# A change to a kernel

A Trainium2 kernel in raw Bass. Each change is traced through the code before it is run; then its result is given, and at the end why.

## The inputs

From the reference program:

~~~python
D_MODEL = 1024
BATCH = 1
SEQ = 256
DEPTH = 1
DEC_BATCH = 1
DEC_SEQ = 1024
PAST_LEN = 512
GRID_W = 64
HEAD_DIM = 128
N_HEADS = D_MODEL // HEAD_DIM
N_KV_HEADS = N_HEADS // 4
Q_BLOCK = 128
ROPE_THETA = 10000.0
ATTN_W = N_HEADS * HEAD_DIM
KV_W = N_KV_HEADS * HEAD_DIM
POOL_WINDOWS = (2, 4, 8, 16)
POOL_GROUPS = len(POOL_WINDOWS)
POOL_W = D_MODEL // 2
POOL_GC = POOL_W // POOL_GROUPS
IN_W = ATTN_W + 2 * KV_W + POOL_W + 2 * D_MODEL
N_EXP_GROUPS = 4
EXP_PER_GROUP = 4
N_EXPERTS = N_EXP_GROUPS * EXP_PER_GROUP
TOP_K = 2
D_EXPERT = 256
EPS = 1e-6
kernel_name = "hybrid_diffusion_prefix_gqa_pool_hiermoe_step"
_drawn_inputs = setup_inputs
def setup_inputs(seed: int = 0) -> dict:
    key = jax.random.key(seed)
    ks = jax.random.split(key, 26)
    f32 = jnp.float32
    nrm = lambda k, shape, s: jax.random.normal(k, shape, f32) * s
    return {
        'x_prompt': nrm(ks[0], (BATCH, SEQ, D_MODEL), 1.0),
        'x_sample': nrm(ks[1], (DEC_BATCH, DEC_SEQ, D_MODEL), 1.0),
        'cache_k': nrm(ks[2], (DEC_BATCH, DEPTH, PAST_LEN, N_KV_HEADS, HEAD_DIM), 1.0),
        'cache_v': nrm(ks[3], (DEC_BATCH, DEPTH, PAST_LEN, N_KV_HEADS, HEAD_DIM), 1.0),
        'c': nrm(ks[4], (DEC_BATCH, D_MODEL), 1.0),
        'c_ctx': nrm(ks[5], (D_MODEL,), 1.0),
        'norm1_g': 1.0 + nrm(ks[6], (DEPTH, D_MODEL), 0.02),
        'norm2_g': 1.0 + nrm(ks[7], (DEPTH, D_MODEL), 0.02),
        'w_ada': nrm(ks[8], (DEPTH, D_MODEL, 6 * D_MODEL), 0.5 * D_MODEL ** -0.5),
        'b_ada': nrm(ks[9], (DEPTH, 6 * D_MODEL), 0.02),
        'w_in': nrm(ks[10], (DEPTH, D_MODEL, IN_W), D_MODEL ** -0.5),
        'q_norm_g': 1.0 + nrm(ks[11], (DEPTH, HEAD_DIM), 0.02),
        'k_norm_g': 1.0 + nrm(ks[12], (DEPTH, HEAD_DIM), 0.02),
        'w_pool': nrm(ks[13], (DEPTH, POOL_GROUPS, POOL_GC, POOL_GC), POOL_GC ** -0.5),
        'pool_scale': 1.0 + nrm(ks[14], (DEPTH, POOL_W), 0.02),
        'w_branch_a': nrm(ks[15], (DEPTH, ATTN_W, D_MODEL), ATTN_W ** -0.5),
        'w_branch_b': nrm(ks[16], (DEPTH, POOL_W, D_MODEL), POOL_W ** -0.5),
        'w_out': nrm(ks[17], (DEPTH, D_MODEL, D_MODEL), D_MODEL ** -0.5),
        'w_router_group': nrm(ks[18], (DEPTH, D_MODEL, N_EXP_GROUPS), D_MODEL ** -0.5),
        'w_router_expert': nrm(ks[19], (DEPTH, D_MODEL, N_EXPERTS), D_MODEL ** -0.5),
        'w_exp_gate': nrm(ks[20], (DEPTH, N_EXPERTS, D_MODEL, D_EXPERT), D_MODEL ** -0.5),
        'w_exp_up': nrm(ks[21], (DEPTH, N_EXPERTS, D_MODEL, D_EXPERT), D_MODEL ** -0.5),
        'w_exp_down': nrm(ks[22], (DEPTH, N_EXPERTS, D_EXPERT, D_MODEL), D_EXPERT ** -0.5),
        'final_norm_g': 1.0 + nrm(ks[23], (D_MODEL,), 0.02),
    }
def setup_inputs(seed=0):
    import zlib
    import numpy as np
    out = dict(_drawn_inputs(seed))
    spreads = {}
    factors = {'cache_k': 8.0,
     'cache_v': 8.0,
     'norm1_g': 2.887,
     'norm2_g': 5.567,
     'q_norm_g': 8.0,
     'k_norm_g': 3.092,
     'pool_scale': 8.0,
     'final_norm_g': 2.902}
    for name, (base, spread) in spreads.items():
        noise = np.random.default_rng([zlib.crc32(name.encode()), seed]).standard_normal(out[name].shape)
        drawn = base * np.exp(spread * noise) if base else spread * noise
        out[name] = __import__('jax').numpy.asarray(drawn.astype(out[name].dtype))
    for name, factor in factors.items():
        out[name] = (out[name] * factor).astype(out[name].dtype)
    return out
~~~

## The kernel

This version passes the check below. Parts that the changes do not touch are left out, as marked.

~~~python
from collections import namedtuple
from contextlib import ExitStack
import numpy as np
import concourse.bass as bass
from concourse import mybir
ALU = mybir.AluOpType
ACT = mybir.ActivationFunctionType
AX = mybir.AxisListType
F32 = mybir.dt.float32
F32R = mybir.dt.float32r
I32 = mybir.dt.int32
P = 128
D = 1024
CTX, LAT, PAST = 256, 1024, 512
TOK = CTX + LAT
TILES = TOK // P
# ... lines 17 to 23 left out
EG, EPG, NE, FE = 4, 4, 16, 256
# ... lines 25 to 36 left out
HOME, T = 2, 108
# ... lines 38 to 40 left out
SPARE = max(min(k * -(-(TOK - HOME * T) // T), (2 * TOK - (HOME * T - T + 1) * k) // T) for k in range(1, NE + 1))
SLOTS = HOMES + SPARE
# ... lines 43 to 46 left out
    def step(self, ins):
        ins.then_inc(self.sem, 1)
        self.n += 1
        self.eng.wait_ge(self.sem, self.extra + self.n)
# ... lines 51 to 55 left out
def build(nc, io, last_block=99):
    with ExitStack() as ctx:
# ... lines 58 to 66 left out
        RA, RHL, RKV, RW, RS, RC = 0, 40 * KB, 120 * KB, 176 * KB, 200 * KB, 205 * KB
        psum = ctx.enter_context(nc.psum_tensor("psum", [P, 4096], F32))
# ... lines 69 to 73 left out
        ident = small("ident", [P, P])
# ... lines 75 to 83 left out
        ssq = small("ssq", [P, TILES])
        rstd = small("rstd", [P, TILES])
        rt = small("rt", [P, TILES])
# ... lines 87 to 119 left out
        sq = [at(f"sq{j}", [P, TOK], F32, RKV + (40 + 5 * j) * KB) for j in range(2)]
# ... lines 121 to 145 left out
        def pass_wait(pool):
            pool.sem_inc(passed, 1)
# ... lines 148 to 161 left out
        with nc.Block() as block:
            @block.sync
            def _(sp):
                sp.dma_start(cc[:], io["cvec"]).then_inc(s["c_in"], 16)
                for t in range(TILES):
                    sp.dma_start(xt[:, t, :], io["x"][t]).then_inc(x_in[t], 16)
                    if t == 0:
                        sp.dma_start(ident[:], io["ident"]).then_inc(s["consts"], 16)
# ... lines 170 to 177 left out
                def load_w(n):
                    sp.wait_ge(s["w_lo1"], n)
                    sp.dma_start(w_raw[:], io["w_in"][bass.ds(n, 1)].rearrange("o p k n -> p (o k) n")).then_inc(s["w_in0"], 16)
                def load_ada(n, j):
# ... lines 182 to 185 left out
                    sp.dma_start(ada[j][:], io["w_ada"][bass.ds(2 * n + j, 1)].rearrange("o p k n -> p (o k) n")).then_inc(s[f"ada_in{j}"], 16)
# ... lines 187 to 199 left out
                def store_gate(i, j):
                    sp.wait_ge(s[f"gate_r{j}"], i + 1)
                    sp.dma_start(io["gates"][bass.ds(2 * i + j, 1)].rearrange("o p n -> p (o n)"), gst[j][:]).then_inc(s[f"gate_st{j}"], 16)
# ... lines 203 to 211 left out
                for c in range(4):
                    sp.wait_ge(s["py_out"], 3 * (c + 1))
                    sp.dma_start(io["poolT"][c], sq[c % 2][:]).then_inc(s["py_st"], 16)
# ... lines 215 to 421 left out
            def _(act):
# ... lines 423 to 429 left out
                for t in range(TILES):
# ... lines 431 to 433 left out
                    nc.scalar.activation(sq_junk[:], xt[:, t, :], ACT.Square, accum_out=ssq[:, t:t + 1]).then_inc(s["x_ss"], 1)
                    if t % 2:
                        act.wait_ge(s["x_ss"], t + 1)
                        h = slice(t - 1, t + 1)
                        nc.scalar.activation(rstd[:, h], ssq[:, h], ACT.Sqrt, bias=eps[:], scale=1.0 / D).then_inc(s["x_sq"], 1)
# ... lines 439 to 443 left out
                def split(n, j):
                    act.wait_ge(s["w_in0"], 16 * (n + 1))
                    act.wait_ge(s[f"mm{j}"], n)
                    nc.scalar.copy(w_hi[j][:], w_raw[:, :, j * P:(j + 1) * P]).then_inc(s[f"w_hi{j}"], 1)
# ... lines 448 to 452 left out
                for n in range(XP_PAIRS):
                    for j in range(2):
# ... lines 455 to 463 left out
                        act.sem_inc(s[f"ps_free{j}"], 1)
                with act.Fori(0, GATE_PAIRS) as i:
                    for j in range(2):
# ... lines 467 to 470 left out
                        act.sem_inc(s[f"ps_free{j}"], 1)
# ... lines 472 to 480 left out
                def square(n, j):
# ... lines 482 to 486 left out
                    nc.scalar.activation(sq[j][:], psum[:, par_sets[j]:par_sets[j] + TOK], ACT.Square).then_inc(s[f"sq_r{j}"], 1)
# ... lines 488 to 509 left out
                def v_rows(j):
# ... lines 511 to 516 left out
                    act.sem_inc(s[f"ps_free{j}"], 1)
# ... lines 518 to 520 left out
                def short_exp(z):
                    act.wait_ge(s["s_neg_max"], z + 1)
                    act.wait_ge(s["s_turned"], 2 * z)
                    for g in range(GRP):
                        nc.scalar.activation(sprob[:, g, :], psum[:, AUX[0] + CTX * g:AUX[0] + CTX * (g + 1)], ACT.Exp,
                                             bias=short_nmax[:, g:g + 1], scale=SCALE, accum_out=short_sum[:, g:g + 1]).then_inc(s["s_exped"], 1)
# ... lines 527 to 567 left out
            def _(pool):
                def split(n, j):
                    pool.wait_ge(s[f"w_hi{j}"], n + 1)
                    nc.gpsimd.tensor_tensor(w_lo[j][:], w_raw[:, :, j * P:(j + 1) * P], w_hi[j][:], ALU.subtract).then_inc(s[f"w_lo{j}"], 1)
# ... lines 572 to 611 left out
            def _(dve):
# ... lines 613 to 621 left out
                dve.sem_inc(s["eps_r"], 1)
# ... lines 623 to 629 left out
                dve.sem_inc(s["c_silu"], 1)
# ... lines 631 to 645 left out
                def first_mods(i):
# ... lines 647 to 649 left out
                    dve.sem_inc(s["fa_mods"], 1)
# ... lines 651 to 664 left out
                for t in range(0, TILES, 2):
# ... lines 666 to 669 left out
                    for u in (t, t + 1):
                        nc.vector.tensor_scalar(xt[:, u, :], xt[:, u, :], rstd[:, u:u + 1], None, ALU.mult).then_inc(s["x_scaled"], 1)
# ... lines 672 to 695 left out
                def loop_mods(n, j):
                    dve.wait_ge(s["ada_turn"], 2 * (n - 4) + j + 1)
                    own.step(turned_mods(bass.ds(4 * n + 2 * j, 2)))
                    dve.sem_inc(s[f"mods_r{j}"], 1)
# ... lines 700 to 705 left out
                dve.sem_inc(s["ada_rows1"], 1)
                dve.sem_inc(s["mods_r1"], 1)
                for c in range(4):
# ... lines 709 to 725 left out
                    dve.sem_inc(s["xp_used"], 1)
# ... lines 727 to 729 left out
                    dve.sem_inc(s["d_done"], 1)
# ... lines 731 to 740 left out
                dve.sem_inc(s["mods_b"], 1)
                def norm_rope(n, j, dst_all, dst_parts):
# ... lines 743 to 746 left out
                    dve.sem_inc(s["rt_r"], 1)
# ... lines 748 to 751 left out
                    dve.sem_inc(s[f"ps_free{j}"], 1)
                    dve.sem_inc(s["rs_used"], 1)
                    dve.sem_inc(s["q_raw"], 1)
# ... lines 755 to 757 left out
                    dve.sem_inc(s["q_sin"], 1)
                    dve.wait_ge(s["q_cos"], 2 * n + j + 1)
                    own.step(nc.vector.tensor_tensor(dst_parts(0, P), dst_parts(0, P), rtmp[:], ALU.add))
# ... lines 761 to 764 left out
                with dve.Fori(0, Q_PAIRS) as i:
                    own.enter(i, 24)
                    for j in range(2):
                        h = bass.ds(2 * i + j, 1)
                        norm_rope(i, j, qT[:, h, :].rearrange("p o n -> p (o n)"),
                                  lambda a, b: qT[a:b, h, CTX:TOK].rearrange("p o n -> p (o n)"))
                        dve.sem_inc(s["q_fin"], 1)
                    own.leave(Q_PAIRS)
                for j in range(2):
                    norm_rope(4, j, kraw[j][:], lambda a, b: kraw[j][a:b, CTX:TOK])
                    dve.sem_inc(s["k_fin"], 1)
# ... lines 776 to 814 left out
        pool_raw = [at(f"pool_raw{k}", [P, TOK], F32, o) for k, o in enumerate((RS, RW + 16 * KB, RHL + 10 * KB, RHL + 15 * KB))]
# ... lines 816 to 824 left out
        wo_hi = [at(f"wo_hi{k}", [P, D], F32R, RKV + 4 * k * KB) for k in range(KC)]
        WO_AT = [RKV + (32 + 4 * k) * KB for k in range(6)] + [RW, RW + 4 * KB]
        wo_raw = [at(f"wo_raw{k}", [P, D], F32, WO_AT[k]) for k in range(KC)]
        wo_lo = [at(f"wo_lo{k}", [P, D], F32R, WO_AT[k]) for k in range(KC)]
        mh = [at(f"mh{j}", [P, KC, P], F32R, A_AT[j]) for j in range(2)]
        ml = [at(f"ml{j}", [P, KC, P], F32R, A_AT[j] + 4 * KB) for j in range(2)]
        x1 = at("x1", [P, TILES, D], F32, RHL)
        gt1_row, m2_row, sh2_row = ([at(f"{n}{q}", [P, KC, P], F32, RHL + (o + 4 * q) * KB) for q in range(2)]
                                    for n, o in (("gt1_row", 40), ("m2_row", 48), ("sh2_row", 56)))
        h2 = [at(f"h2_{j}", [P, D], F32, RHL + (64 + 4 * j) * KB) for j in range(2)]
# ... lines 835 to 843 left out
        for n in ("b_hi b_lo a_hi a_lo wo_hi wo_lo at_hi at_lo pl_hi pl_lo rows_ps rows_r rows_st mmB mmA b_out a_out a_in0 a_in1 ga_in merged last "
                  "mh ml mmO o_gated o_x1 sq rt turned x1T logit cst_ps consts wr w_scaled casts h2 h2_st0 h2_st1").split():
# ... lines 846 to 852 left out
        row_in = {(n, q): loaded[2 * i + q] for i, n in enumerate(("m2", "sh2", "gt1")) for q in range(2)}
# ... lines 854 to 868 left out
        for n in ("q_hi_r q_lo_r scored neg_max exped turned0 turned1 turned2 t_hi0 t_hi1 t_hi2 t_lo0 t_lo1 t_lo2 "
                  "pv_unit pv_out dve_c fill zero v_hi v_lo inv spread row").split():
            s["a_" + n] = sem("b2_" + n)
        for n in "gate0 gate1 st".split():
# ... lines 873 to 883 left out
        def over_units(eng, prologue, step, epilogue, own=None, per=0, merge_weights=lambda: None):
# ... lines 885 to 924 left out
        past = routed("past", [P, SPARE, NE])
        owner = routed("owner", [P, SPARE])
# ... lines 927 to 942 left out
        ids = kept("ids", [P, SLOTS], I32)
        wrow = kept("wrow", [P, SPARE], I32)
        n_spare = kept("n_spare", [P, 1], I32)
        out_ids = kept("out_ids", [P, SLOTS], I32)
# ... lines 947 to 954 left out
        for n in "g_max e_sum e_dif e_w mask ranks onehot ids_ps weights_ps x_row dve_c".split():
# ... lines 956 to 959 left out
        dn_hi = [at(f"dn_hi{q}", [P, 2, D], F32R, RKV + (32 + 8 * q) * KB) for q in range(2)]
        dn_raw = [at(f"dn_raw{q}", [P, 2, D], F32, RKV + (48 + 8 * q) * KB) for q in range(2)]
        dn_lo = [at(f"dn_lo{q}", [P, 2, D], F32R, RKV + (48 + 8 * q) * KB) for q in range(2)]
        xg = [at(f"xg{j}", [P, D], F32, RA + (32 + 4 * j) * KB) for j in range(2)]
        xT = [at(f"xT{q}", [P, KC, 4 * T], F32R, (RW + 8 * KB, RHL + 60 * KB)[q]) for q in range(2)]
        yst = [at(f"yst{j}", [P, D], F32, RHL + (40 + 4 * j) * KB) for j in range(2)]
# ... lines 966 to 972 left out
        x_row = [kept(f"x_row{j}", [P, 1], I32) for j in range(2)]
        y_row = [kept(f"y_row{j}", [P, 1], I32) for j in range(2)]
        w_gu = io["w_gu"].rearrange("(e p) (c k n) -> e p c k n", p=P, k=KC, n=2 * P)
        w_dn = io["w_dn"].rearrange("(e p) (k n) -> e p k n", p=P, n=D)
# ... lines 977 to 982 left out
        for n in ("pool_c xg0 xg1 turned x_hi x_lo gu_in00 gu_in01 gu_in10 gu_in11 dn_in0 dn_in1 gu_hi gu_lo dn_hi dn_lo "
                  "gu gu_x gu_s prod sig hid hid_hi hid_lo down y y_st0 y_st1").split():
            s["e_" + n] = sem("b5_" + n)
        for n in "rows final all".split():
            s["f_" + n] = sem("b6_" + n)
        for n in "pool_c in turned xT gu sig hid_s hid hid_turned hidT down y y_st".split():
# ... lines 989 to 991 left out
        def over_experts(eng, step, own=None, per=0):
# ... lines 993 to 1003 left out
        def later(e, n):
            return not isinstance(e, int) or e >= n
        def more(e, n):
            return not isinstance(e, int) or e + n < NE
        LG, SHIFT, RANKS, COUNTS, IDS, WEIGHTS = 3072, 3584, 0, 512, 1024, 1536
        TURN = 2048
        def if_spare(eng, body):
            n = eng.value_load(n_spare[0:1, 0:1], min_val=0, max_val=SPARE)
# ... lines 1012 to 1020 stand in the diff
            def _(sp):
                for q in range(2):
                    sp.dma_start(wb_raw[q][:], io["w_merge_b"][q]).then_inc(b_in[q], 16)
                for j in range(2):
                    sp.wait_ge(s[f"c_gate{j}"], 1)
# ... lines 1026 to 1031 left out
                for t in range(TILES + 2):
                    sp.dma_start(io["y_sum"][t * P:(t + 1) * P, :], stage[:, 0:D]).then_inc(s["a_fill"], 16)
# ... lines 1034 to 1058 left out
                def load_x(t):
                    sp.dma_start(x1[:, t, :], io["x"][t]).then_inc(landed[t], 16)
                def load_row(name, dst, q):
                    sp.dma_start(dst[q][:], row_of(name, q)).then_inc(row_in[name, q], 16)
                def store_h2(t):
                    sp.wait_ge(s["m_h2"], t + 1)
                    sp.dma_start(io["h2d"][t * P:(t + 1) * P, :], h2[t % 2][:]).then_inc(s[f"m_h2_st{t % 2}"], 16)
# ... lines 1066 to 1120 left out
                def load_gu(e, q, c):
                    sp.wait_ge(s["e_gu"], 2 * e + c - 3)
                    sp.dma_start(gu_raw[q][:, c], w_gu[bass.ds(e, 1), :, c].rearrange("o p k n -> p (o k) n")).then_inc(s[f"e_gu_in{q}{c}"], 16)
                def load_dn(e, q):
                    sp.wait_ge(s["e_down"], 2 * e - 2)
                    sp.dma_start(dn_raw[q][:], w_dn[bass.ds(e, 1)].rearrange("o p k n -> p (o k) n")).then_inc(s[f"e_dn_in{q}"], 16)
                def step(e, q):
                    if more(e, 2):
                        load_gu(e + 2, q, 0)
                        load_gu(e + 2, q, 1)
                    if later(e, 1) and more(e, 1):
                        load_dn(e + 1, 1 - q)
# ... lines 1133 to 1139 left out
                sp.dma_start(final_g[:], io["final_g"].broadcast_to([P, D])).then_inc(s["f_final"], 16)
# ... lines 1141 to 1143 left out
                for t in range(TILES):
                    sp.wait_ge(s["f_normed"], t + 1)
                    sp.dma_start(io["y"][t * P:(t + 1) * P, :], x1[:, t, :]).then_inc(s["f_st"], 16)
                sp.wait_ge(s["f_st"], 16 * TILES)
            @block.gpsimd
            def _(pool):
                def split(x, w=None):
                    if not isinstance(x.u, int) or x.u > 1:
                        pool.wait_ge(s["a_scored"], 12 * x.u - 12)
                    if w:
                        pool.wait_ge(s["a_t_lo1"], uses(w, 1) + 1)
                    q = qT[:, x.kv * GRP:(x.kv + 1) * GRP, bass.ds(x.tok, P)]
                    pass_wait(pool)
                    nc.gpsimd.tensor_copy(q_hi[x.par][:], q).then_inc(s["a_q_hi_r"], 1)
                    pool.wait_ge(s["a_q_hi_r"], x.u + 1)
                    if w:
                        pool.wait_ge(s["a_t_lo1"], uses(w, 2) + 1)
                    pass_wait(pool)
                    nc.gpsimd.tensor_tensor(q_lo[x.par][:], q, q_hi[x.par][:], ALU.subtract).then_inc(s["a_q_lo_r"], 1)
                def step(w, x, n, second=False):
                    if n is not None:
                        split(n, w)
                def merge_weights():
                    nc.gpsimd.memset(stage[:, 0:D], 0.0).then_inc(s["a_zero"], 1)
                pool.wait_ge(s["a_q_hi_r"], 1)
                pool.wait_ge(s["a_q_lo_r"], 1)
                over_units(pool, lambda: split(units[1]), step, lambda x: None, merge_weights=merge_weights)
                for j in range(2):
                    pool.wait_ge(s[f"m_h2_st{j}"], 8 * TILES)
                for j in range(2):
                    pool.wait_ge(s["r_x_row"], j + 1)
                    pass_wait(pool)
                    nc.gpsimd.indirect_dma_start(xg[j][0:T, :], None, io["h2d"], bass.IndirectOffsetOnAxis(x_row[j][0:T, :], 0)).then_inc(s[f"e_xg{j}"], 16)
                own = Tally(pool, s["e_pool_c"])
# ... lines 1178 to 1186 stand in the diff
                    pass_wait(pool)
                    nc.gpsimd.indirect_dma_start(io["y_sum"], bass.IndirectOffsetOnAxis(y_row[r][0:T, :], 0), yst[r][0:T, :], None,
                                                 compute_op=ALU.add).then_inc(s[f"e_y_st{r}"], 16)
                def step(e, q):
                    if more(e, 2):
                        load_x(e + 2, 0)
                        load_x(e + 2, 1)
                    if later(e, 1):
                        add_y(e - 1, 0)
                        add_y(e - 1, 1)
# ... lines 1197 to 1205 left out
                def body():
                    with pool.Fori(0, SPARE) as i:
                        own.enter(i, 3)
                        pass_wait(pool)
                        own.step(nc.gpsimd.tensor_copy(x_row[0][0:T, :], ids[0:T, bass.ds(i + HOMES, 1)]))
                        own.step(nc.gpsimd.tensor_copy(x_row[1][:], wrow[:, bass.ds(i, 1)]))
                        for dst, rows, index in ((xg[0][0:T, :], io["h2d"], x_row[0][0:T, :]),
                                                 (gu_raw[0][:].rearrange("p c k n -> p (c k n)"), io["w_gu"], x_row[1][:]),
                                                 (dn_raw[0][:].rearrange("p k n -> p (k n)"), io["w_dn"], x_row[1][:])):
                            pass_wait(pool)
                            nc.gpsimd.indirect_dma_start(dst, None, rows, bass.IndirectOffsetOnAxis(index, 0)).then_inc(s["o_in"], 16)
                        own.step(nc.gpsimd.tensor_copy(y_row[0][0:T, :], out_ids[0:T, bass.ds(i + HOMES, 1)]))
                        pool.wait_ge(s["o_y"], i + 1)
                        pass_wait(pool)
                        nc.gpsimd.indirect_dma_start(io["y_sum"], bass.IndirectOffsetOnAxis(y_row[0][0:T, :], 0), yst[0][0:T, :], None,
                                                     compute_op=ALU.add).then_inc(s["o_y_st"], 16)
                        pool.wait_ge(s["o_y_st"], 16 * i + 16)
                        own.leave(SPARE)
                if_spare(pool, body)
                pool.sem_inc(s["f_all"], 1)
            @block.tensor
            def _(pe):
# ... lines 1228 to 1262 left out
                def block_(x, g):
                    if g == 0:
                        pe.wait_ge(s["a_exped"], 4 * x.u + 4)
                    for c in chunks(x, g):
                        b = c % 3
                        pe.wait_ge(s[f"a_t_lo{b}"], uses(x, g))
                        for h in range(GRP):
                            o = TP + 512 * b + h * P
                            k = keys_at(h, c // 4) + c % 4 * P
                            mm = pe.transpose(psum[:, o:o + P], prob[x.par][:, h, k:k + P], ident[:])
# ... lines 1273 to 1275 left out
                def tail(x):
# ... lines 1277 to 1281 left out
                    for h in range(GRP):
                        o = SPREAD + h * P
                        mm = pe.transpose(psum[:, o:o + P], einv[:, x.par, h:h + 1].broadcast_to([P, P]), ident[:])
# ... lines 1285 to 1287 left out
                def step(w, x, n, second=False):
                    for g in range(GRP):
                        block_(w, g)
                        if g < GRP - 1:
                            head(x, g + 1)
                    if n is not None:
                        head(n, 0)
                    tail(w)
# ... lines 1296 to 1314 left out
                pe.transpose(psum[0:12 * KC, LG:LG + P], mods[:].rearrange("p c q -> p (c q)"), ident[:])
                pe.transpose(psum[0:2 * KC, LG + P:LG + 2 * P], m2[:].rearrange("p c q -> p (c q)"), ident[:]).then_inc(s["m_rows_ps"], 1)
# ... lines 1317 to 1335 left out
                def turn(t):
                    pe.wait_ge(s["m_o_x1"], t + 1)
                    pe.wait_ge(s["m_x1T"], t)
                    for k in range(KC):
                        mm = pe.transpose(psum[:, TURN + k * P:TURN + (k + 1) * P], x1[:, t, k * P:(k + 1) * P], ident[:])
# ... lines 1341 to 1409 left out
                def turn(e, r):
                    pe.wait_ge(s[f"e_xg{r}"], 16 * e + 16)
# ... lines 1412 to 1417 left out
                    for k in range(KC):
                        mm = pe.transpose(dst[:, k // 4, k % 4, :], xg[r][0:T, k * P:(k + 1) * P], ident[0:T, 0:T])
                    mm.then_inc(s["e_turned"], 1)
                def gate_up(e, q, c):
# ... lines 1422 to 1424 left out
                    if later(e, 1):
# ... lines 1426 to 1435 left out
                def down(e, q, r):
# ... lines 1437 to 1441 left out
                    if later(e, 1) and o:
                        pe.wait_ge(s["e_y"], 2 * e + r)
                    elif r and o:
                        pe.wait_ge(s["e_y"], 1)
                    for n, (x, w) in enumerate(((hid_hi, dn_hi), (hid_hi, dn_lo), (hid_lo, dn_hi))):
# ... lines 1447 to 1451 left out
                def step(e, q):
                    if later(e, 2) and more(e, 1):
                        turn(e + 1, 0)
                    gate_up(e, q, 0)
                    if not later(e, 2):
                        turn(e + 1, 0)
                    if later(e, 1):
                        down(e - 1, 1 - q, 0)
                    if more(e, 1):
                        turn(e + 1, 1)
                    gate_up(e, q, 1)
                    if later(e, 1):
                        down(e - 1, 1 - q, 1)
# ... lines 1465 to 1469 left out
                def body():
                    with pe.Fori(0, SPARE) as i:
                        pe.wait_ge(s["o_in"], 48 * i + 48)
                        for k in range(KC):
                            mm = pe.transpose(x_turned[:, k // 4, k % 4, :], xg[0][0:T, k * P:(k + 1) * P], ident[0:T, 0:T])
# ... lines 1475 to 1481 left out
                        for c in range(2):
                            mm = pe.transpose(psum[:, HT_PS + c * T:HT_PS + (c + 1) * T], hid_s[0:T, c, :], ident[0:T, 0:T])
                        mm.then_inc(s["o_hid_turned"], 1)
                        pe.wait_ge(s["o_hidT"], i + 1)
                        for h in range(2):
                            for c in range(2):
                                mm = pe.matmul(psum[0:T, Y_PS + 512 * h:Y_PS + 512 * (h + 1)], hidT_s[:, c, :], dn_raw[0][:, c, 512 * h:512 * (h + 1)],
# ... lines 1489 to 1494 stand in the diff
                    if g == 0 and (not isinstance(x.u, int) or x.u > 1):
                        for b in range(3):
                            act.wait_ge(s[f"a_turned{b}"], 4 * x.u - 4)
                        act.wait_ge(s["a_inv"], x.u - 1)
                    act.wait_ge(s["a_neg_max"], 4 * x.u + g + 1)
                    nc.scalar.activation(prob[x.par][:, g, 0:x.keys], psum[:, scores_at(x, g):scores_at(x, g) + x.keys], ACT.Exp, bias=nmax[:, x.par, g:g + 1],
                                         scale=SCALE, accum_out=esum[:, x.par, g:g + 1]).then_inc(s["a_exped"], 1)
# ... lines 1502 to 1512 left out
                def step(w, x, n, second=False):
                    for g in range(GRP):
                        high(w, 3 * g + 1)
                        high(w, 3 * g + 2)
                        if g < GRP - 1:
                            high(w, 3 * g + 3)
                            head(x, g + 1)
                        if second:
                            v_high(1, g)
                    row(w)
                    if n is not None:
                        head(n, 0)
                    high(x, 0)
                def prologue():
                    act.sem_inc(s["a_row"], 1)
# ... lines 1528 to 1590 left out
                for t in range(TILES):
# ... lines 1592 to 1595 left out
                    nc.scalar.activation(h2[t % 2][:], x1[:, t, :], ACT.Square, accum_out=ssq[:, t:t + 1]).then_inc(s["m_sq"], 1)
                    act.wait_ge(s["m_sq"], t + 1)
                    nc.scalar.activation(rstd[:, t:t + 1], ssq[:, t:t + 1], ACT.Sqrt, bias=eps[:], scale=1.0 / D).then_inc(s["m_rt"], 1)
                    act.wait_ge(s["m_turned"], t + 1)
                    act.wait_ge(s["m_logit"], t)
                    nc.scalar.copy(x1T[:].rearrange("p k n -> p (k n)"), psum[:, TURN:TURN + D]).then_inc(s["m_x1T"], 1)
# ... lines 1602 to 1609 left out
                def x_high(e, q, r):
                    act.wait_ge(s["e_turned"], 2 * e + r + 1)
                    if later(e, 2):
# ... lines 1613 to 1621 left out
                def from_low(e, c):
                    act.wait_ge(s["e_gu"], 2 * e + c + 1)
                    if later(e, 1):
                        act.wait_ge(s["e_gu_s"], 2 * e + c - 1)
                    nc.scalar.copy(gu_x[c][:], products(c)[:, :, 2 * T:4 * T]).then_inc(s["e_gu_x"], 1)
                def sigmoid(e, c):
                    act.wait_ge(s["e_gu_s"], 2 * e + c + 1)
                    if later(e, 1):
                        act.wait_ge(s["e_hid"], 2 * e + c - 1)
                    nc.scalar.activation(sig[c][:], gu_s[c][:, 0, :], ACT.Sigmoid).then_inc(s["e_sig"], 1)
                def hidden_high(e, q, c):
                    act.wait_ge(s["e_hid"], 2 * e + c + 1)
                    if later(e, 2):
                        act.wait_ge(s["e_down"], 2 * e - 2)
                    nc.scalar.copy(hid_hi[q][:, c, :], hid[c][:]).then_inc(s["e_hid_hi"], 1)
                def y_out(e, r):
                    act.wait_ge(s["e_down"], 2 * e + r + 1)
                    if later(e, 1):
                        act.wait_ge(s[f"e_y_st{r}"], 16 * e)
                    o = Y_PS if more(e, 1) else (Y_PS, 0)[r]
                    nc.scalar.mul(yst[r][0:T, :], psum[0:T, o:o + D], w_slot[0:T, bass.ds(2 * e + r, 1)]).then_inc(s["e_y"], 1)
                def step(e, q):
                    if later(e, 1) and more(e, 1):
                        x_high(e + 1, 1 - q, 0)
                    if more(e, 1):
                        gu_high(e + 1, 1 - q, 0)
                    from_low(e, 0)
                    if not later(e, 1):
                        x_high(1, 1, 0)
                        x_high(1, 1, 1)
                    sigmoid(e, 0)
                    hidden_high(e, q, 0)
                    if later(e, 1):
                        y_out(e - 1, 0)
                        if more(e, 1):
                            x_high(e + 1, 1 - q, 1)
                    if more(e, 1):
                        gu_high(e + 1, 1 - q, 1)
                    dn_high(e, q)
                    from_low(e, 1)
                    sigmoid(e, 1)
                    hidden_high(e, q, 1)
                    if later(e, 1):
                        y_out(e - 1, 1)
# ... lines 1666 to 1670 left out
                def body():
                    with act.Fori(0, SPARE) as i:
                        gate = psum[0:T, 0:2 * FE].rearrange("p (c h n) -> p c h n", c=2, h=2)[:, :, 0, :]
                        act.wait_ge(s["o_turned"], i + 1)
                        nc.scalar.copy(x_s[:].rearrange("p (b k) t -> p b k t", b=2), x_turned).then_inc(s["o_xT"], 1)
                        act.wait_ge(s["o_gu"], i + 1)
                        nc.scalar.activation(sig_s[0:T], gate, ACT.Sigmoid).then_inc(s["o_sig"], 1)
                        act.wait_ge(s["o_hid_turned"], i + 1)
# ... lines 1679 to 1688 stand in the diff
            @block.vector
            def _(dve):
                own = Tally(dve, s["a_dve_c"])
                def head(x, g):
                    at_ = lambda b: psum[:, scores_at(x, g) + keys_at(g, b):scores_at(x, g) + keys_at(g, b) + 512]
                    dve.wait_ge(s["a_scored"], banks_scored(x, g) + 1)
# ... lines 1695 to 1712 left out
                def out(x):
                    dve.wait_ge(s["a_row"], x.u + 2)
                    dve.wait_ge(s["a_pv_unit"], x.u + 1)
                    nc.vector.tensor_tensor(qT[:, x.kv * GRP:(x.kv + 1) * GRP, bass.ds(x.tok, P)],
# ... lines 1717 to 1721 left out
                def step(w, x, n, second=False):
                    for g in range(GRP):
                        low(w, 3 * g + 1)
                        if g < GRP - 1:
                            head(x, g + 1)
                        elif n is not None:
                            head(n, 0)
                        low(w, 3 * g + 2)
                        if g < GRP - 1:
                            low(w, 3 * g + 3)
                        if second:
                            v_low(1, g)
                    inverse_sums(x)
                    out(w)
                    low(x, 0)
# ... lines 1737 to 1760 left out
                dve.sem_inc(s["a_pv_out"], 1)
# ... lines 1762 to 1795 left out
                def gated(c, g, w):
                    v = stage[:, g:g + w]
                    own.step(tt(v, v, psum[:, par_sets[c % 2] + g:par_sets[c % 2] + g + w], ALU.mult))
                    return tt(merged[:, c, g:g + w], merged[:, c, g:g + w], v, ALU.add)
                for c in range(KC - 1):
# ... lines 1801 to 1806 left out
                    dve.sem_inc(s["m_a_out"], 1)
                    tt(merged[:, c, :], merged[:, c, :], stage[:], ALU.add).then_inc(s["m_merged"], 1)
# ... lines 1809 to 1815 left out
                for g, w in GROUPS:
                    gated(KC - 1, g, w).then_inc(s["m_last"], 1)
# ... lines 1818 to 1823 left out
                def add_out(t):
# ... lines 1825 to 1829 left out
                    own.step(tt(h2[t % 2][:], psum[:, o:o + D], gt1_row[q][:].rearrange(rows), ALU.mult))
                    dve.sem_inc(s["m_o_gated"], 1)
                    dve.wait_ge(landed[t], X_IN[t])
                    tt(x1[:, t, :], x1[:, t, :], h2[t % 2][:], ALU.add).then_inc(s["m_o_x1"], 1)
                def inverse_root(t):
                    r, a, b = rstd[:, t:t + 1], nsq[:, t:t + 1], ntmp[:, t:t + 1]
                    dve.wait_ge(s["m_rt"], t + 1)
                    own.step(ts(a, ssq[:, t:t + 1], 1.0 / D, EPS, ALU.mult, ALU.add))
# ... lines 1838 to 1840 left out
                    own.step(ts(b, b, -0.5, 1.5, ALU.mult, ALU.add))
                    own.step(tt(r, r, b, ALU.mult))
                def modulate(t):
# ... lines 1844 to 1846 left out
                    own.step(nc.vector.scalar_tensor_tensor(h2[t % 2][:], x1[:, t, :], rstd[:, t:t + 1], m2_row[q][:].rearrange(rows), ALU.mult, ALU.mult))
                    tt(h2[t % 2][:], h2[t % 2][:], sh2_row[q][:].rearrange(rows), ALU.add).then_inc(s["m_h2"], 1)
# ... lines 1849 to 1858 left out
                own.step(tt(logits[:], psum[:, LG:LG + TILES * NR].rearrange("p (t n) -> p t n", n=NR), rstd[:].unsqueeze(2).broadcast_to([P, TILES, NR]), ALU.mult))
                for q, (a, b) in enumerate(((0, CTX_TILES), (CTX_TILES, TILES))):
                    own.step(tt(logits[:, a:b, :], logits[:, a:b, :], shift_logit[:, q:q + 1, :].broadcast_to([P, b - a, NR]), ALU.add))
# ... lines 1862 to 1873 left out
                dve.sem_inc(s["r_g_max"], 1)
# ... lines 1875 to 1879 left out
                own.step(ts(rest[:], pick[0][:], -1.0, 1.0, ALU.mult, ALU.add))
                own.step(tt(rest[:], rest[:], e_in[:], ALU.mult))
                own.step(ts(e_in[:], pick[0][:], -3.0e38, None, ALU.mult))
                own.step(tt(rest[:], rest[:], e_in[:], ALU.add))
                first_max(pick[1], eeq, rest[:], v2[:])
                own.step(tt(v2[:], v2[:], v1[:], ALU.subtract))
                dve.sem_inc(s["r_e_dif"], 1)
                for c in range(2):
                    own.step(tt(chosen[c][:].rearrange("p t e g -> p t g e"), gsel[:].unsqueeze(3).broadcast_to(g44), pick[c][:].unsqueeze(2).broadcast_to(g44), ALU.mult))
                own.step(tt(either[:], chosen[0][:].rearrange("p t e g -> p t (e g)"), chosen[1][:].rearrange("p t e g -> p t (e g)"), ALU.add))
                dve.sem_inc(s["r_mask"], 1)
# ... lines 1891 to 1894 left out
                own.step(ts(v1[:], wexp[:], 1.0, None, ALU.add))
# ... lines 1896 to 1911 left out
                own.step(ts(starts[:], starts[:], float(T), float(T * (HOMES - HOME)), ALU.mult, ALU.add))
# ... lines 1913 to 1915 left out
                own.step(tt(place[:], rank, tabs["home"].unsqueeze(1).broadcast_to(te), ALU.add))
                own.step(tt(place[:], place[:], beyond[:], ALU.add))
# ... lines 1918 to 1923 left out
                own.step(ts(posA[:], flat, 1.0 / T, -(T - 1) / (2.0 * T), ALU.mult, ALU.add))
                own.step(ts(posA[:], posA[:], WHOLE, None, ALU.add))
                own.step(ts(posA[:], posA[:], -WHOLE, None, ALU.add))
                own.step(nc.vector.scalar_tensor_tensor(posB[:], posA[:], -float(T), flat, ALU.mult, ALU.add))
# ... lines 1928 to 1936 left out
                own.step(ts(ids[0:T, :], psum[0:T, IDS:IDS + SLOTS], -1.0, 0.0, ALU.add, ALU.max))
                for j in range(2):
                    nc.vector.tensor_copy(x_row[j][0:T, :], ids[0:T, j:j + 1]).then_inc(s["r_x_row"], 1)
                own.step(tt(past[:], tabs["slot"][:, 0:SPARE].unsqueeze(2).broadcast_to([P, SPARE, NE]),
                            ends[:].unsqueeze(1).broadcast_to([P, SPARE, NE]), ALU.is_ge))
                own.step(nc.vector.reduce_sum(owner[:], past[:], AX.X))
                own.step(ts(owner[:], owner[:], float(NE - 1), float(P), ALU.min, ALU.mult))
                own.step(tt(owner[:], owner[:], tabs["row"].broadcast_to([P, SPARE]), ALU.add))
# ... lines 1945 to 1948 left out
                own.step(nc.vector.scalar_tensor_tensor(out_ids[0:T, :], id_sum[0:T, :], -1.0, trash[0:T, :], ALU.add, ALU.add))
                dve.wait_ge(s["r_weights_ps"], 1)
                own.step(nc.vector.tensor_copy(w_slot[0:T, :], psum[0:T, WEIGHTS:WEIGHTS + SLOTS]))
                own.step(tt(w_slot[0:T, :], w_slot[0:T, :], psum[0:T, WEIGHTS + SLOTS:WEIGHTS + 2 * SLOTS], ALU.add))
# ... lines 1953 to 1963 left out
                def hidden(e, c):
                    dve.wait_ge(s["e_gu_x"], 2 * e + c + 1)
                    if later(e, 1):
                        dve.wait_ge(s["e_hid"], 2 * e + c - 1)
                    tt(gu_s[c][:], products(c)[:, :, 0:2 * T], gu_x[c][:], ALU.add).then_inc(s["e_gu_s"], 1)
# ... lines 1969 to 1972 left out
                    if later(e, 1):
# ... lines 1974 to 1978 left out
                def step(e, q):
                    if later(e, 1) and more(e, 1):
                        x_low(e + 1, 1 - q, 0)
                    if more(e, 1):
                        gu_low(e + 1, 1 - q, 0)
                    if not later(e, 1):
                        x_low(1, 1, 0)
                        x_low(1, 1, 1)
                    hidden(e, 0)
                    hidden_low(e, q, 0)
                    if later(e, 1) and more(e, 1):
                        x_low(e + 1, 1 - q, 1)
                    if more(e, 1):
                        gu_low(e + 1, 1 - q, 1)
                    else:
                        dn_low(e, q)
                    hidden(e, 1)
                    hidden_low(e, q, 1)
                    if more(e, 1):
                        dn_low(e, q)
# ... lines 1999 to 2003 left out
                def body():
                    with dve.Fori(0, SPARE) as i:
# ... lines 2006 to 2010 left out
                if_spare(dve, body)
                own = Tally(dve, s["f_dve_c"])
                tt, ts = nc.vector.tensor_tensor, nc.vector.tensor_scalar
                def gate(t):
                    dve.wait_ge(landed[t], Y_IN[t])
# ... lines 2016 to 2022 stand in the diff
                    own.step(ts(a, ssq[:, t:t + 2], 1.0 / D, EPS, ALU.mult, ALU.add))
                    own.step(nc.vector.reciprocal(r, r))
                    own.step(tt(b, r, r, ALU.mult))
                    own.step(tt(b, b, a, ALU.mult))
# ... lines 2027 to 2039 stand in the diff
                        finish(t - 2)
                finish(TILES - 2)
        return {}
ROUTE_TABLES = [("desc", EG), ("before", P), ("tile0", FILLS), ("upto", NE * NE), ("home", NE), ("slot", SLOTS), ("token", TILES),
                ("col", P), ("row", 1), ("trash", SLOTS)]
ROUTE_W = sum(w for _, w in ROUTE_TABLES)
# ... lines 2046 to 2068 left out
def inverse_counts():
    out = np.zeros((4, TOK), np.float32)
    for g, w in enumerate((2, 4, 8, 16)):
# ... lines 2072 to 2075 left out
def layouts(a):
# ... lines 2077 to 2084 left out
    return {
        "x": c(np.concatenate([a["x_prompt"][0], a["x_sample"][0]]).reshape(TILES, P, D)),
# ... lines 2087 to 2089 left out
        "ident": np.eye(P, dtype=np.float32),
        "w_ada": pairs(a["w_ada"][0]), "w_in": c(w_in),
        "w_merge_a": columns(a["w_branch_a"][0]), "w_merge_b": columns(a["w_branch_b"][0]), "w_out": c(a["w_out"][0].reshape(KC, P, D)),
# ... lines 2093 to 2097 left out
        "w_dn": c(a["w_exp_down"][0].reshape(NE, 2, P, D)[turns].transpose(0, 2, 1, 3).reshape(NE * P, -1)),
        "final_g": c(a["final_norm_g"][None, :]),
# ... lines 2100 to 2102 left out
def kernel(**inputs):
# ... lines 2104 to 2110 left out
    io = {name: nc.dram_tensor("in_" + name, a.shape, f32, kind="ExternalInput").ap() for name, a in arrays.items()}
    for name, shape in (("y", (TOK, D)), ("out_k", (KV, HD, CTX)), ("out_v", (KV, HD, CTX))):
        io[name] = nc.dram_tensor(name, shape, f32, kind="ExternalOutput").ap()
    for name, shape in (("gates", (2 * KC, P, TOK)), ("poolT", (4, P, TOK)), ("rows", (14 * KC, P)), ("h2d", (TOK, D)), ("y_sum", (TOK + 2 * P, D))):
        io[name] = nc.dram_tensor(name, shape, f32).ap()
# ... lines 2116 to 2118 left out
    return r["y"][:CTX].reshape(1, CTX, D), r["y"][CTX:].reshape(1, LAT, D), cache[0], cache[1]
~~~

## The check

Each version is built for the chip and then run in the instruction-level simulator with its race detector on. The run must end, and the outputs must be finite and agree with the reference within bounds. A version can fail by a data race, a semaphore race, a deadlock, NaN or inf, wrong values, a read of memory that it has not written, or a refusal by the build. The simulator fills memory that was never written with NaN and refuses most reads of bytes that still belong to an earlier tile.

## Change 1, to the kernel above

~~~diff
--- before.py
+++ after.py
@@ -1012,9 +1012,13 @@
             with eng.If(n > 0):
                 body()
         y = [at(f"y_{t}", [P, D], F32, RKV + 4 * t * KB) for t in range(TILES)]
+        BY_PE = (0, 1, 2, 3, 4, 6, 8)
+        BY_DVE = [t for t in range(TILES) if t not in BY_PE]
+        def total(t):
+            return psum[:, 1024 * (BY_PE.index(t) % 4):1024 * (BY_PE.index(t) % 4) + D] if t in BY_PE else x1[:, t, :]
         final_g = at("final_g", [P, D], F32, RA + 24 * KB)
         junk = [at(f"junk{j}", [P, D], F32, RA + (28 + 4 * j) * KB) for j in range(2)]
-        for n in "gated sum sq rt normed st dve_c".split():
+        for n in "clear gated sum summed sq rt normed st dve_c".split():
             s["f_" + n] = sem("b6_" + n)
         with nc.Block() as block:
             @block.sync
@@ -1178,9 +1182,10 @@
                 def load_x(e, r):
                     pool.wait_ge(s["e_turned"], 2 * e + r - 1)
                     pass_wait(pool)
-                    own.step(nc.gpsimd.tensor_copy(x_row[r][0:T, :], ids[0:T, bass.ds(2 * e + r, 1)]))
+                    own.step(nc.gpsimd.tensor_copy(x_row[r][0:T, :], out_ids[0:T, bass.ds(2 * e + r, 1)]))
                     pass_wait(pool)
-                    nc.gpsimd.indirect_dma_start(xg[r][0:T, :], None, io["h2d"], bass.IndirectOffsetOnAxis(x_row[r][0:T, :], 0)).then_inc(s[f"e_xg{r}"], 16)
+                    nc.gpsimd.indirect_dma_start(xg[r][0:T, :], None, io["h2d"], bass.IndirectOffsetOnAxis(x_row[r][0:T, :], 0),
+                                                 bounds_check=TOK - 1, oob_is_err=False).then_inc(s[f"e_xg{r}"], 16)
                 def add_y(e, r):
                     pool.wait_ge(s["e_y"], 2 * e + r + 1)
                     own.step(nc.gpsimd.tensor_copy(y_row[r][0:T, :], out_ids[0:T, bass.ds(2 * e + r, 1)]))
@@ -1489,6 +1494,25 @@
                                                start=(c == 0), stop=(c == 1))
                         mm.then_inc(s["o_down"], 1)
                 if_spare(pe, body)
+                def residual(t):
+                    n = BY_PE.index(t)
+                    if n >= 4:
+                        pe.wait_ge(s["f_normed"], BY_PE[n - 4] + 1)
+                    for h in (0, 512):
+                        pe.matmul(total(t)[:, h:h + 512], ident[:], x1[:, t, h:h + 512], start=True, stop=False)
+                def join(t):
+                    pe.wait_ge(s["f_gated"], t + 1)
+                    for h in (0, 512):
+                        mm = pe.matmul(total(t)[:, h:h + 512], ident[:], y[t][:, h:h + 512], start=False, stop=True)
+                    mm.then_inc(s["f_sum"], 1)
+                pe.wait_ge(s["e_y"], 2 * NE)
+                pe.wait_ge(s["f_clear"], 1)
+                for t in BY_PE[0:4]:
+                    residual(t)
+                for n, t in enumerate(BY_PE):
+                    join(t)
+                    if 3 <= n < len(BY_PE) - 1:
+                        residual(BY_PE[n + 1])
             @block.scalar
             def _(act):
                 def head(x, g):
@@ -1679,10 +1703,15 @@
                         nc.scalar.copy(hidT_s[:].rearrange("p c n -> p (c n)"), psum[:, HT_PS:HT_PS + 2 * T]).then_inc(s["o_hidT"], 1)
                         act.wait_ge(s["o_down"], i + 1)
                         nc.scalar.mul(yst[0][0:T, :], psum[0:T, Y_PS:Y_PS + D], w_slot[0:T, bass.ds(i + HOMES, 1)]).then_inc(s["o_y"], 1)
+                    act.wait_ge(s["o_y"], SPARE)
                 if_spare(act, body)
+                act.sem_inc(s["f_clear"], 1)
                 for t in range(TILES):
-                    act.wait_ge(s["f_sum"], t + 1)
-                    nc.scalar.activation(junk[t % 2][:], x1[:, t, :], ACT.Square, accum_out=ssq[:, t:t + 1]).then_inc(s["f_sq"], 1)
+                    if t in BY_PE:
+                        act.wait_ge(s["f_sum"], BY_PE.index(t) + 1)
+                    else:
+                        act.wait_ge(s["f_summed"], BY_DVE.index(t) + 1)
+                    nc.scalar.activation(junk[t % 2][:], total(t), ACT.Square, accum_out=ssq[:, t:t + 1]).then_inc(s["f_sq"], 1)
                     act.wait_ge(s["f_sq"], t + 1)
                     if t % 2:
                         nc.scalar.activation(rstd[:, t - 1:t + 1], ssq[:, t - 1:t + 1], ACT.Sqrt, bias=eps[:], scale=1.0 / D).then_inc(s["f_rt"], 1)
@@ -2016,7 +2045,7 @@
                     tt(y[t][:], y[t][:], gt2_row[int(t >= CTX_TILES)][:].rearrange("p k n -> p (k n)"), ALU.mult).then_inc(s["f_gated"], 1)
                 def join(t):
                     dve.wait_ge(s["f_gated"], t + 1)
-                    tt(x1[:, t, :], x1[:, t, :], y[t][:], ALU.add).then_inc(s["f_sum"], 1)
+                    tt(x1[:, t, :], x1[:, t, :], y[t][:], ALU.add).then_inc(s["f_summed"], 1)
                 def finish(t):
                     dve.wait_ge(s["f_rt"], t // 2 + 1)
                     r, a, b = rstd[:, t:t + 2], nsq[:, t:t + 2], ntmp[:, t:t + 2]
@@ -2027,13 +2056,14 @@
                     own.step(ts(b, b, -0.5, 1.5, ALU.mult, ALU.add))
                     own.step(tt(r, r, b, ALU.mult))
                     for u in (t, t + 1):
-                        nc.vector.scalar_tensor_tensor(x1[:, u, :], x1[:, u, :], rstd[:, u:u + 1], final_g[:], ALU.mult, ALU.mult).then_inc(s["f_normed"], 1)
+                        nc.vector.scalar_tensor_tensor(x1[:, u, :], total(u), rstd[:, u:u + 1], final_g[:], ALU.mult, ALU.mult).then_inc(s["f_normed"], 1)
                 dve.wait_ge(s["f_rows"], 32)
                 for t in range(0, TILES, 2):
                     gate(t)
                     gate(t + 1)
-                    join(t)
-                    join(t + 1)
+                    for u in (t, t + 1):
+                        if u in BY_DVE:
+                            join(u)
                     if t == 2:
                         dve.wait_ge(s["f_final"], 16)
                     if t:
~~~

### Trace

1. The hunks, in order.
- H1: adds `BY_PE = (0,1,2,3,4,6,8)`, `BY_DVE = [5,7,9]`, `total(t)` (PSUM or `x1`), semaphores `f_clear`, `f_summed`.
- H2: GpSimd `load_x` takes indices from `out_ids`, with `bounds_check=TOK - 1, oob_is_err=False`; touches `x_row`, `xg`, `h2d`.
- H3: PE `residual` and `join`, identity matmuls into PSUM; waits `f_normed`, `f_gated`, `e_y`, `f_clear`; increments `f_sum`.
- H4: ACT waits `o_y`, increments `f_clear`, squares `total(t)` after `f_sum` or `f_summed`.
- H5: DVE `join` increments `f_summed`.
- H6: DVE `finish` reads `total(u)`; `join` only for `BY_DVE`.

2. H1, PSUM map. `TILES` = 1280/128 = 10. Offsets `1024 * (index % 4)`: tile 0 → 0 (banks 0-1), tile 1 → 1024 (2-3), tile 2 → 2048 (4-5), tile 3 → 3072 (6-7), tile 4 → 0, tile 6 → 1024, tile 8 → 2048. The highest end is 4096, the width of `psum`. Each matmul writes 512 fp32 columns at a multiple of 512, one bank.

3. H2, who has written `out_ids` before `load_x(2, 0)` copies it? DVE writes it with `scalar_tensor_tensor(out_ids[0:T, :], id_sum..., -1.0, trash..., ALU.add, ALU.add)`, several instructions after the two `tensor_copy(x_row[j]...).then_inc(s["r_x_row"], 1)`. The old source `ids` was written before those increments, so the pool's `wait_ge(s["r_x_row"], j + 1)` covered it. That wait does not cover `out_ids`.
`step(0)` calls `load_x(2, 0)` first, which waits `e_turned >= 2*2+0-1 = 3`. On PE, `step(0)` runs `gate_up(0, q, 0)` and then, since `not later(0, 2)`, `turn(1, 0)`. That is the third turn, after `turn(0,0)` and `turn(0,1)`. So `e_turned = 3` follows the matmuls of `gate_up(0,0)`. Those consume low halves made by DVE `x_low`/`gu_low`, which stand in DVE program order after the `own.step` that completes `out_ids`. The waits of `gate_up` and the pool prologue are left out. The printed order points to a closed chain, and `add_y` reads `out_ids` behind `e_y` as before.

4. H2, skipped rows. For a filled slot both tables give the token: `ids` = max(sum − 1, 0) and `out_ids` = `id_sum` − 1 + `trash`. The construction of `trash` is left out. `y_sum` has `TOK + 2 * P` rows, so empty slots point to rows ≥ 1280, and `bounds_check = 1279` skips them.
Does a skipped row leave unwritten bytes in `xg[r]`? The first gathers, for expert 0, still use the DVE-written `x_row` from `ids`, clamped to ≥ 0, and fill all rows `0:T` of `xg[0]` and `xg[1]`. A later skipped row keeps an earlier token's finite `h2d` row.
Columns of the transposed `xT` are independent per slot. The result of such a slot is scattered through `y_row` = `out_ids` to a trash row beyond the ten tiles read back. The real rows are unchanged.
The Trainium skill, page "DMA: Bandwidth & Descriptors", states that on SWDGE all 16 engines post their increment whatever the shape, which matches `e_xg >= 16 * e + 16`. On skipped indices in particular the Trainium skill does not say.

5. H3, entry. All eight banks are now overwritten: are the expert-phase readers finished? `y_out` runs twice per expert, so `e_y` reaches 32 = `2 * NE`. The last `y_out` waited on `e_down`, which follows the `gu_s` → `hid` chain, so the DVE and ACT reads of `products` are done.
With spares, ACT waits `o_y >= SPARE` inside the `If`, after `Fori(0, SPARE)` has incremented it `SPARE` times. Each `o_y` follows `o_down` ← `o_hidT` ← `o_hid_turned` ← the DVE hidden product. `f_clear` is incremented after the `If` on both branches. It is a sequencer increment, but it stands behind that wait, or behind `e_y`, which PE awaits itself.

6. H3, reads. `x1[:, t]` was written in the merge phase, and PE `turn(t)` waited `m_o_x1 >= t + 1` there. `x1`, `y` and `ident` are fp32 SBUF tensors with 128 partitions. `start=True` clears only its own bank, and `join` adds into the same banks with no other start in between. In `join(t)`, `f_gated >= t + 1` matches the gate order 0..9. DVE does not touch `y[t]` again for PE tiles. The identity product reproduces x1 + y in fp32 accumulation.

7. The PE sequence: res 0,1,2,3; join 0,1,2,3; res 4 (waits `f_normed >= 1`); join 4; res 6 (≥ 2); join 6; res 8 (≥ 3); join 8. `f_sum` counts 1..7 in `BY_PE` order, and ACT waits for `index + 1`. At n = 6 the condition `3 <= n < 6` is false, so no index overruns.

8. The DVE sequence: gate 0,1; gate 2,3; finish(0); gate 4,5; join 5; finish(2); gate 6,7; join 7; finish(4); gate 8,9; join 9; finish(6); finish(8). Is there a cycle?
- finish(0) needs `f_rt >= 1` ← squares 0,1 ← joins 0,1 ← gates 0,1. It gives `f_normed = 2`.
- res 4 and join 4 proceed (`f_gated >= 5`). finish(2) needs squares 2,3 only and gives `f_normed = 4`.
- finish(4) needs `f_sum >= 5` and `f_summed >= 1`, both available.
- res 6 needs 2, join 6 needs gate 6, issued before finish(4). res 8 needs 3; join 8 needs gate 8, issued before finish(6).
- finish(8) needs `f_sum >= 7` and `f_summed >= 3`.
Every wait is met by an earlier event.

9. Bank collisions. The Trainium skill, page "PSUM — Partial Sum Buffer", makes any two engines on one bank and quadrant an error, reads included. For each tile the order is PE → `f_sum` → ACT square → `f_sq` wait → sqrt → `f_rt` → DVE read → `f_normed` → next residual.
- Banks 0-1: res 4 waits for norm 0. Norm 1 reads banks 2-3 meanwhile.
- Banks 2-3: res 6 waits for norm 1.
- Banks 4-5: res 8 waits `f_normed >= 3`, tile 2; tile 3 sits in 6-7.
- While DVE reads tiles 2,3 (banks 4-7), ACT may read tile 4 (0-1). While DVE reads tile 4, ACT may read tile 6 (2-3). While DVE reads tile 6, ACT may read tile 8 (4-5).
The concurrent pairs are disjoint throughout.

10. H6, the write to `x1[:, u]` against the PE read in `residual(u)`. The same page states that matmuls complete in program order, so `f_sum` on the last `join` matmul covers the residual, and the chain of step 9 reaches DVE. The instruction takes one PSUM tensor input, `final_g` from SBUF and an SBUF pointer scalar, which is legal. The SP stores still wait `f_normed >= t + 1`. For tiles 5, 7, 9, DVE join → `f_summed` → ACT → `f_rt` orders the read in `finish`. The ACT accumulator writes keep their `f_sq` waits.

11. Weighing. The PSUM rotation, counts and exits close on printed waits. The riskiest new access is the GpSimd read of `out_ids` in `load_x(2, 0)`, closed by `pool.wait_ge(s["e_turned"], 2 * e + r - 1)` through `gate_up(0,0)`, a chain partly in omitted lines. The skipped rows keep data from earlier gathers. The forecast is a pass.

Verdict before the run: it passes the check (chance of passing: 77 in 100).

### Result

The version failed with a data race.

~~~text
RaceCondition: Single-core race (core 0)
READ(out_ids_3261) without proper synchronization with prior op WRITE(out_ids_3261) which is DVE instruction #1121, but this READ is only synchronized with DVE instructions through #1112.
Prior Instruction I-10715 : DVE TensorScalarPtr wait:S[b4_dve_c]>=161 out=[dt.int32@out_ids_3261_set:[[52, 108], [1, 52]]] in=[dt.float32@id_sum_3256_set:[[52, 108], [1, 52]], -1, dt.float32@trash_3257_set:[[52, 108], [1, 52]]] op0=AluOpType.add reverse0=False op1=AluOpType.add reverse1=False apply_transpose=False is_tensor_scalar_addr=False is_scalar_tensor_tensor=True is_tensor_tensor_scan=False negate_second_output=False  update:S[b4_dve_c]++1
Current Instruction I-3773 :  PL TensorCopy out=[dt.int32@x_row0_3298_set:[[1, 108], [1, 1]]] in=[dt.int32@out_ids_3261_set+2:[[52, 108], [1, 1]]]  update:S[b5_pool_c]++1
~~~

## Trying a fix

The READ is Pool's copy into `x_row0` from `out_ids` at `+2`. With `bass.ds(2 * e + r, 1)` column 2 means e = 1, r = 0: `load_x(1, 0)`, likely called in the left-out prologue, not the `load_x(2, 0)` of step 3. Its wait is only `e_turned >= 1`, met by expert 0's first turn, which needs the gather behind `r_x_row`. DVE raises `r_x_row` before it writes `out_ids`: the read is synchronized through DVE #1112, the write is #1121. Changing the source from `ids` to `out_ids` in `load_x` set this off. A repair can order the completed write before the first `load_x`. `f_clear` can carry it: DVE increments it after the write's `own.step`, Pool awaits 1 after the expert-0 gathers, and PE's exit wait becomes 2.

~~~diff
--- before.py
+++ after.py
@@ -1179,4 +1179,5 @@
                     pass_wait(pool)
                     nc.gpsimd.indirect_dma_start(xg[j][0:T, :], None, io["h2d"], bass.IndirectOffsetOnAxis(x_row[j][0:T, :], 0)).then_inc(s[f"e_xg{j}"], 16)
+                pool.wait_ge(s["f_clear"], 1)
                 own = Tally(pool, s["e_pool_c"])
                 def load_x(e, r):
@@ -1507,5 +1508,5 @@
                     mm.then_inc(s["f_sum"], 1)
                 pe.wait_ge(s["e_y"], 2 * NE)
-                pe.wait_ge(s["f_clear"], 1)
+                pe.wait_ge(s["f_clear"], 2)
                 for t in BY_PE[0:4]:
                     residual(t)
@@ -1977,4 +1978,5 @@
                 own.step(nc.vector.scalar_tensor_tensor(trash[0:T, :], id_sum[0:T, :], 0.0, tabs["trash"][0:T, :], ALU.is_equal, ALU.mult))
                 own.step(nc.vector.scalar_tensor_tensor(out_ids[0:T, :], id_sum[0:T, :], -1.0, trash[0:T, :], ALU.add, ALU.add))
+                dve.sem_inc(s["f_clear"], 1)
                 dve.wait_ge(s["r_weights_ps"], 1)
                 own.step(nc.vector.tensor_copy(w_slot[0:T, :], psum[0:T, WEIGHTS:WEIGHTS + SLOTS]))
~~~

`own.step` waits for the `out_ids` write before DVE increments `f_clear`, so every later `load_x` reads finished indices. ACT's increment comes after the expert phase, which needs Pool's gathers, so it cannot satisfy Pool's wait early; PE's count of 2 includes both. No printed DVE line between `r_x_row` and `out_ids` awaits Pool, so a deadlock is unlikely. The hidden risk is the rest of the change, the skipped rows and the PSUM joins, which had not yet been reached. Chance of passing: 82 in 100.

The patched version passed the check.

The run confirms that no race is left on `out_ids`; the patched version was not run on a chip. The patch cures the fault: Pool's wait on `f_clear` follows the completed write. It keeps the whole change: `load_x` still takes its indices from `out_ids`, now after the write. That the calls for expert 1 stand in a prologue is an inference from the column in the message and the printed counts; those lines are left out. The skipped rows and the PSUM joins passed with the rest, untested alone.

## Why change 1 failed

The rule comes from the message: a read needs a semaphore chain from a write by another engine. In the kernel before the change the copy read `ids`, whose `own.step` completes before the `r_x_row` increments that the pool awaits, so even a call whose `e_turned` wait adds nothing was covered.

A chip is exposed too. The Trainium skill, "Trainium Architecture — The Big Picture", says engines synchronize only through semaphores and calls unsynced access to the same memory a real hazard. A stale index would gather a wrong row or skip one. How often DVE loses this race is not run.

The trace in hindsight. Step 3 found the gap ("That wait does not cover `out_ids`") and then tested the wrong call: "`step(0)` calls `load_x(2, 0)` first". It assumed that expert 2 is the first to pass through `load_x` and never asked who gathers expert 1.

The printed code shows the hole. The opening gathers serve expert 0, `step` loads only `e + 2`, and `turn(e, r)` waits `e_xg{r} >= 16 * e + 16`. PE's `step(0)` runs `turn(1, 0)`, so a second gather into `xg[0]` must come earlier. The third-turn chain of step 3 itself depends on it.

Step 11 repeated the error by naming `load_x(2, 0)` as the riskiest read. The patched version passed with the PSUM map and the bank order of steps 2 and 9 unchanged.

To carry over. When a helper in a pipelined loop switches to a table written later than the old one, trace what orders the new table's write before its earliest call: the helper's own wait at that index, and the waits that its engine has already passed. Infer prologue calls from the consumer's counts when the loop body only loads `e + 2`.
